# A change to a kernel

A Trainium2 kernel in raw Bass. Each change is traced through the code before it is run; then its result is given, and at the end why.

## The inputs

From the reference program:

~~~python
D_MODEL = 1024
BATCH = 1
SEQ = 256
DEPTH = 2
N_A_LAYERS = DEPTH // 2
N_B_LAYERS = DEPTH - N_A_LAYERS
N_DENSE = (DEPTH + 1) // 2
N_MOE = DEPTH // 2
D_RNN = D_MODEL
RNN_BLOCKS = 8
RNN_BLOCK_W = D_RNN // RNN_BLOCKS
CONV_W = 4
LRU_C = 8.0
HEAD_DIM = 64
N_Q_HEADS = D_MODEL // HEAD_DIM
N_KV_HEADS = 4
GROUP = N_Q_HEADS // N_KV_HEADS
WINDOW = 128
BLOCK = 128
ROPE_THETA = 10000.0
D_FF = 3 * D_MODEL
N_EXPERTS = 8
TOP_K = 2
D_FF_EXPERT = 7 * D_MODEL // 2
EPS = 1e-6
F32 = jnp.float32
kernel_name = "hybrid_rglru_yoco_swa_sink_moe"
~~~

The reference program's inputs, by name, type and shape:

~~~text
x: float32 [1, 256, 1024]
c: float32 [1, 1024]
positions: int32 [1, 256]
ada_w: float32 [2, 1024, 6144]
ada_b: float32 [2, 6144]
mix_norm: float32 [2, 1024]
ffn_norm: float32 [2, 1024]
a_w_in: float32 [1, 1024, 2048]
a_conv_w: float32 [1, 4, 1024]
a_conv_b: float32 [1, 1024]
a_gx_w: float32 [1, 8, 128, 128]
a_gx_b: float32 [1, 1024]
a_ga_w: float32 [1, 8, 128, 128]
a_ga_b: float32 [1, 1024]
a_lambda: float32 [1, 1024]
a_w_out: float32 [1, 1024, 1024]
kv_norm: float32 [1024]
kv_ada_w: float32 [1024, 2048]
kv_ada_b: float32 [2048]
w_kv: float32 [1024, 512]
k_norm: float32 [64]
b_w_q: float32 [1, 1024, 1024]
b_q_norm: float32 [1, 64]
b_sinks: float32 [1, 16]
b_w_o: float32 [1, 1024, 1024]
f_w_gu: float32 [1, 1024, 6144]
f_w_down: float32 [1, 3072, 1024]
m_router: float32 [1, 1024, 8]
m_w_gu: float32 [1, 8, 1024, 7168]
m_w_down: float32 [1, 8, 3584, 1024]
~~~

## The kernel

This version passes the check below. Parts that the changes do not touch are left out, as marked.

~~~python
import math
from contextlib import ExitStack
import concourse.bass as bass
from concourse import mybir
F32 = mybir.dt.float32
I32 = mybir.dt.int32
F32R = mybir.dt.float32r
BF16 = mybir.dt.bfloat16
ALU = mybir.AluOpType
ACT = mybir.ActivationFunctionType
AX = mybir.AxisListType
P = 128
D = 1024
SEQ = 256
KC = D // P
NB = SEQ // P
D_FF = 3 * D
FE = 7 * D // 2
E = 8
HD = 64
# ... lines 21 to 24 left out
CAP = 96
NBLK = -(-SEQ // CAP)
RING = 7
WB = 4
SLOT = 4096
UC = 512
PAIRS_DENSE = D_FF // (2 * P)
TB = 32
# ... lines 33 to 36 left out
SEG = SW // 4
# ... lines 38 to 46 left out
BLOCKS = [TBLKS] + [2 if r < FEW else TBLKS for r in SLOT_RANK]
# ... lines 48 to 51 left out
class Signal:
    def __init__(self, sem):
        self.sem, self.n = sem, 0
    def up(self, ins):
        ins.then_inc(self.sem, 1)
        self.n += 1
def build(nc, x, c, positions, inv_freq, ada_w, ada_b, mix_norm, ffn_norm, a_w_in, a_conv_w, a_conv_b,
# ... lines 59 to 61 left out
    with ctx:
        def sb(name, shape, dt=F32):
            return ctx.enter_context(nc.sbuf_tensor(name, shape, dt))
        def sem(name):
            return ctx.enter_context(nc.semaphore(name))
# ... lines 67 to 79 left out
        ident = sb("ident", [P, P])
        ones = sb("ones", [P, P])
        mean_w = sb("mean_w", [P, P])
        before = sb("before", [P, P], BF16)
# ... lines 84 to 88 left out
        silu = sb("silu", [P, 2, SEQ])
# ... lines 90 to 114 left out
        sums = sb("sums", [P, P])
        psum = ctx.enter_context(nc.psum_tensor("psum", [P, 8, 512], F32))
        bank = [psum[:, i, :] for i in range(8)]
# ... lines 118 to 132 left out
        with ExitStack() as region:
            dhi = shared("dhi", [P, WB, 1024], F32R)
            fh = shared("fh", [P, KC, SEQ], F32R)
            fl = shared("fl", [P, KC, SEQ], F32R)
            dlo = shared("dlo", [P, WB, 1024], F32R)
            gh = shared("gh", [P, 2, 2, SEQ], F32R)
            gl = shared("gl", [P, 2, 2, SEQ], F32R)
# ... lines 140 to 159 left out
        Pb = [part.rearrange("p (b n) -> p b n", b=2) for part in (
# ... lines 161 to 174 left out
        back = silu[:, :, :].rearrange("p b n -> p (b n)")
# ... lines 176 to 204 left out
        ada_rowed = sem("ada_rowed")
        ada_mm = sem("ada_mm")
        row_mm = sem("row_mm")
        row_done = sem("row_done")
        ada_done = sem("ada_done")
# ... lines 210 to 225 left out
        lru_beta = sem("lru_beta")
        mix_done = sem("mix_done")
        fx_ready = sem("fx_ready")
        fh_ready = sem("fh_ready")
        fl_ready = sem("fl_ready")
        dhi_ready = sem("dhi_ready")
        dlo_ready = sem("dlo_ready")
# ... lines 233 to 238 stand in the diff
        rope_d = sem("rope_d")
        qsq_done = sem("qsq_done")
        ss_done = sem("ss_done")
        rq_done = sem("rq_done")
        rope_done = sem("rope_done")
        qk_tp = sem("qk_tp")
        qkT_done = sem("qkT_done")
# ... lines 246 to 362 left out
        def used_up_to(sets, kind, e, t):
            return PER_SET * (sets.index((kind, e, t)) + 1)
        def step_order(pairs):
            for t in range(pairs + 1):
                for part in range(4 if t < pairs else 0):
                    yield t, part
                for part in range(4, 6 if t else 4):
                    yield t - 1, part
        dense_steps = list(step_order(PAIRS_DENSE))
        DSTEPS = len(dense_steps)
        def ada_ops_beside(n):
            ops = KC * ADA_IN_DENSE
            return [(10 + m // KC, m % KC) for m in range(ops * n // DSTEPS, ops * (n + 1) // DSTEPS)]
        def ada_summed_by(t):
            return [v for n, (p, _) in enumerate(dense_steps) for v, k in ada_ops_beside(n)
                    if k == KC - 1 and dense_pair_time(n) == t]
        def ada_events():
            sum_at, turn_at = {}, {}
            for t in range(PAIRS_DENSE):
                n = dense_steps.index((t, 3))
                for i, v in enumerate(ada_summed_by(t)):
                    sum_at[v], turn_at[v] = n + 2 * i, n + 2 * i + 2
            return sum_at, turn_at
        def dense_pair_time(n):
            return next((dense_steps[m][0] for m in range(n + 1, DSTEPS) if dense_steps[m][1] == 0), PAIRS_DENSE)
        def ada_beside(t):
            n = ADA_IN_DENSE
            return range(10 + n * t // PAIRS_DENSE, 10 + n * (t + 1) // PAIRS_DENSE)
        ada_sum_at_step, ada_turn_at_step = ada_events()
        ADA_LATE = [v for v in range(10, 10 + ADA_IN_DENSE) if ada_turn_at_step.get(v, DSTEPS) >= DSTEPS]
        def ada_unit(v):
            w, v0 = (ada_w[0], 0) if v < 12 else (kv_ada_w, 12) if v < 16 else (ada_w[1], 16)
            unit(("ada", v), cols_of(w, (v - v0) * UC), ada_used(v))
        def in_unit(i):
            unit(("in", i), cols_of(a_w_in[0], i * UC), (xb_full if i < 2 else yb_full, 2 * (i % 2) + 2))
        def out_unit(i):
# ... lines 399 to 417 left out
        for t in range(PAIRS_DENSE):
            unit(("gu", t), gate_up_of(f_w_gu[0], D_FF, t), (dlo_ready, dense_steps.index((t, 3)) + 1))
            if t % 2:
                unit(("down", t // 2), down_of(f_w_down[0], t // 2), (dlo_ready, dense_steps.index((t, 5)) + 1))
# ... lines 422 to 456 left out
        def after(eng, sem, v):
            if not isinstance(v, int) or v > 0:
                eng.wait_ge(sem, v)
# ... lines 460 to 473 left out
        def dense_raw(t, part):
            row = part if part < 4 else 2 * (t % 2) + part - 4
            s = full_at[name_of[("gu", t) if part < 4 else ("down", t // 2)]][0]
# ... lines 477 to 481 left out
        gate_banks, up_banks = psum[:, 0:3, :], psum[:, 3:6, :]
        y_banks = psum[:, 6:8, :].rearrange("p b n -> p (b n)")
        listed = rank[:, 2, :, :]
        pieces = [(n, i) for i in range(2) for n in range(NB)]
        picked = lambda e, k: psum[:, 3 + k // 4, (k % 4) * CAP:(k % 4) * CAP + TB * BLOCKS[e]]
        side_bank = lambda T: bank[(0, 1, 6, 7)[T]]
        gate_bank = lambda k: bank[(4, 5)[k % 2]]
# ... lines 489 to 494 stand in the diff
        pos_bank = bank[0][:, 4 * E:7 * E]
        o_half = lambda a: bank[(0, 1, 7, 2)[a // 2]][:, SEQ * (a % 2):SEQ * (a % 2) + SEQ]
        heads_bank = bank[6]
        turned_bank = bank[7]
        CONSTS = 15 + SORTED
        rows = [(pb_rows, 88, c[0]),
                (pa_rows, 0, ada_b[0]), (pa_rows, 48, kv_ada_b), (pa_rows, 64, ada_b[1]),
# ... lines 502 to 508 left out
        def _(sp):
# ... lines 510 to 513 left out
            for u, parts in enumerate(units):
# ... lines 515 to 536 left out
            for s, (kind, e, t) in enumerate(moe_sets):
# ... lines 538 to 542 left out
            for p, (n, i) in enumerate(pieces):
# ... lines 544 to 547 left out
            def job(j, e, blk=0):
                gu = m_w_gu[0][bass.ds(e, 1)].rearrange("o r n -> (o r) n")
                down = m_w_down[0][bass.ds(e, 1)].rearrange("o r n -> (o r) n")
                for s, (kind, _, t) in enumerate(job_sets):
# ... lines 552 to 566 left out
        def _(pool):
            made = Signal(consts)
            def do(ins):
                made.up(ins)
# ... lines 571 to 573 left out
            do(nc.gpsimd.memset(ones[:, :], 1.0))
            do(nc.gpsimd.memset(mean_w[:, :], 1.0 / D))
            do(nc.gpsimd.memset(cpad[:, :, :], 0.0))
            do(nc.gpsimd.affine_select(out=ident[:, :], in_=ones[:, :], compare_op=ALU.is_equal, fill=0.0, base=0,
                                       pattern=[[-1, P]], channel_multiplier=1))
            do(nc.gpsimd.affine_select(out=sums[:, :], in_=ones[:, :], compare_op=ALU.is_gt, fill=0.0, base=0,
                                       pattern=[[1, P]], channel_multiplier=-1))
            do(nc.gpsimd.tensor_copy(before[:, :], sums[:, :]))
            do(nc.gpsimd.tensor_copy(ones_b[:, :], ones[:, :]))
            do(nc.gpsimd.memset(mask[:, :], 0.0))
            for i, (sign, op) in enumerate(((1, ALU.is_ge), (-1, ALU.is_gt), (1, ALU.is_ge))):
# ... lines 585 to 598 left out
        def _(act):
            step = Signal(act_step)
            def then(ins, signal=None):
                s = signal or step
                s.up(ins)
# ... lines 604 to 611 left out
            table(ACT.Silu)
            act.wait_ge(cols_ready, 1)
            cr = Signal(cact_ready)
            then(nc.scalar.activation(cact[:, :], cols[:, CB_C:CB_C + 8], ACT.Silu), cr)
            then(nc.scalar.activation(cpad[:, :, 0], cact[:, :], ACT.Copy), cr)
# ... lines 617 to 634 left out
            def row_out(v):
                act.wait_ge(row_mm, v + 1)
                then(nc.scalar.activation(ada_acc(v), row_bank(v)[:, :], ACT.Copy), rd)
# ... lines 638 to 647 left out
                act.wait_ge(xn_done, k // 2 + 1)
                act.wait_ge(mod_ready, 1)
                then(nc.scalar.activation(H[:, k, :], A[:, k, :], ACT.Identity, scale=aff[:, k:k + 1],
                                          bias=mod[:, k:k + 1]), h_sig)
            table(ACT.Sigmoid)
            gf, ls, bt, yf = Signal(gate_free), Signal(lru_a), Signal(lru_beta), Signal(yb_free)
            def ada_copy(v):
# ... lines 655 to 661 stand in the diff
                    then(nc.scalar.activation(C[:, k, :], side_bank(T)[:, SEQ * (k % 2):SEQ * (k % 2) + SEQ],
                                              ACT.Identity, scale=cols[:, CB_CONVW + 24 + k:CB_CONVW + 25 + k],
                                              bias=cols[:, CB_CONVB + k:CB_CONVB + k + 1]), tp)
            def gate_acts(k):
                act.wait_ge(gate_full, k + 1)
                then(nc.scalar.activation(A[:, k, :], gate_bank(k)[:, 0:SEQ], ACT.Sigmoid,
                                          bias=cols[:, CB_GAB + k:CB_GAB + k + 1]))
# ... lines 669 to 700 left out
            def dense_hi(n):
                t, part = dense_steps[n]
                if part == 0 or (part == 4 and t % 2 == 0):
                    slot, at = full_at[name_of[("gu", t) if part == 0 else ("down", t // 2)]]
                    act.wait_ge(ring_full[slot], at)
                if n >= WB:
                    act.wait_ge(dense_used, n - WB + 1)
                else:
                    act.wait_ge(mix_done, KC)
                nc.scalar.activation(dhi[:, n % WB, :], dense_raw(t, part), ACT.Copy).then_inc(dhi_ready, 1)
            for n in range(WB):
                dense_hi(n)
            norm(1, [])
            for k in range(KC):
                act.wait_ge(fx_ready, k + 1)
                nc.scalar.activation(fh[:, k, :], A[:, k, :], ACT.Copy).then_inc(fh_ready, 1)
            for n, (t, part) in enumerate(dense_steps):
                if n >= WB:
                    dense_hi(n)
                for v, at in ada_sum_at_step.items():
                    if at + WB == n:
                        ada_copy(v)
# ... lines 723 to 734 stand in the diff
            ra = Signal(rope_a)
            act.wait_ge(rope_d, 1)
            then(nc.scalar.activation(sin2[:, :, 32:64], ang[:, :, :], ACT.Sin), ra)
            then(nc.scalar.activation(turn[:, :, :], ang[:, :, :], ACT.Abs), ra)
            then(nc.scalar.activation(cos2[:, :, 0:32], turn[:, :, :], ACT.Sin, scale=-1.0, bias=half_pi[:, 0:1]), ra)
            norm(2, [(H, 16, 48), (C, 24, 64)])
            qs, rq, qk = Signal(qsq_done), Signal(rq_done), Signal(qkT_done)
# ... lines 742 to 755 left out
            def copy_T(T):
# ... lines 757 to 759 left out
                then(nc.scalar.activation(dst[:, c0:c0 + 4, n * P:(n + 1) * P],
                                          turned_bank[:, :].rearrange("p (a n) -> p a n", a=4), ACT.Copy), qk)
# ... lines 762 to 781 left out
            def copy_p(p):
# ... lines 783 to 785 left out
                then(nc.scalar.activation(PT[:, 2 * (p % 2):2 * (p % 2) + 2, :], psum[:, 4:6, 0:3 * P], ACT.Copy), pt)
            exps(0)
            copy_T(4)
            for p in range(NH // 2):
                if p + 1 < NH // 2:
                    exps(p + 1)
                if p == 1:
                    for at, v in enumerate((27, 26)):
                        act.wait_ge(late_mm, at + 1)
                        nc.scalar.activation(late_acc[:, v - 26, :], late_bank(v)[:, :], ACT.Copy).then_inc(late_done, 1)
# ... lines 796 to 803 left out
            for half in range(2):
                act.wait_ge(xrow_tp, half + 1)
                for n in range(NB):
                    then(nc.scalar.activation(squared, xrow_bank(n, half)[:, :], ACT.Square,
                                              accum_out=row_sq[:, n, half:half + 1]), xsq)
# ... lines 809 to 812 left out
            for half in range(2):
                for n in range(NB):
                    then(nc.scalar.activation(htok[:, n, 512 * half:512 * half + 512], xrow_bank(n, half)[:, :],
                                              ACT.Identity, scale=row_rstd[:, n:n + 1]), ht)
            for n in range(NB):
                for half in (1, 0):
                    nc.scalar.activation(acc[:, n, 512 * half:512 * half + 512], xrow_bank(n, half)[:, :],
                                         ACT.Copy).then_inc(xrow_done, 1)
            act.wait_ge(rt_d, 1)
            then(nc.scalar.activation(rts[:, 4, :], rts[:, 3, :], ACT.Exp), Signal(rt_a))
            def take(first):
                for i in range(2):
                    act.wait_ge(xg_mm, first + i)
                    for k in range(4 * i, 4 * i + 4):
                        ins = nc.scalar.activation(xe[:, 0, k, :], bank[6 + i][:, (k % 4) * CAP:(k % 4 + 1) * CAP],
                                                   ACT.Identity, scale=aff[:, 32 + k:33 + k], bias=mod[:, 88 + k:89 + k])
                    ins.then_inc(xe_ready, 1)
            def scale_rows(e):
                act.wait_ge(rows_mm, e)
                for k in range(KC):
                    ins = nc.scalar.activation(xe[:, e % 2, k, 0:TB * BLOCKS[e]], picked(e, k), ACT.Identity,
                                               scale=aff[:, 32 + k:33 + k], bias=mod[:, 88 + k:89 + k])
                ins.then_inc(xe_scaled, 1)
            def copy_turned(e):
                n = TB * BLOCKS[e]
                act.wait_ge(turn_mm, e + 1)
                nc.scalar.activation(selT[0:n, :], bank[5][0:n, 0:SEQ], ACT.Copy).then_inc(turn_set, 1)
            def g2_bias():
                act.dma_start(g2row[:, :], ada_b[1][None, 5 * D:6 * D].to_broadcast([P, D])).then_inc(g2_bias_in, 16)
            def silu_few(q, g_end):
                act.wait_ge(unit_used, g_end)
                after(act, hs_ready, q)
                nc.scalar.activation(sg[:, 0:2, :], gate_banks[:, 0:2, 0:SEG], ACT.Silu).then_inc(silu_ready, 1)
            def silu_of(q, g_end):
                act.wait_ge(unit_used, g_end)
                after(act, hs_ready, q)
                nc.scalar.activation(sg[:, :, :], gate_banks[:, :, 0:SEG], ACT.Silu).then_inc(silu_ready, 1)
            def last_quarter(b, signal):
                return nc.scalar.activation(y[TB * b:TB * b + TB, 768:1024], y_banks[96:128, 256 * b:256 * b + 256],
                                            ACT.Copy).then_inc(signal, 1)
            def y_out(e):
                act.wait_ge(unit_used, used_up_to(moe_sets, "d", e, SUPERS - 1))
                after(act, add_mm, len(pieces) * e)
                if not three[e]:
                    nc.scalar.activation(y[0:CAP_FEW, 512:1024], y_banks[CAP_FEW:P, 0:512], ACT.Copy).then_inc(y_moved, 1)
# ... lines 858 to 862 left out
            for s, (kind, e, t) in enumerate(moe_sets):
# ... lines 864 to 875 left out
            def job(j, e, blk=0):
                take(j * 2 + (3 - 2 * E))
                for s, (kind, _, t) in enumerate(job_sets):
# ... lines 879 to 881 left out
                nc.scalar.activation(y[0:CAP, 0:768], y_banks[0:CAP, 0:768], ACT.Copy).then_inc(y_plain, 1)
# ... lines 883 to 885 left out
                nc.scalar.activation(selT, bank[7][0:CAP, 0:SEQ], ACT.Copy).then_inc(selT_ready, 1)
# ... lines 887 to 889 left out
        def _(dve):
            step = Signal(dve_step)
            v_ = nc.vector
            def then(ins, signal=None):
                s = signal or step
                s.up(ins)
# ... lines 896 to 903 left out
            ad, mr, rw = Signal(ada_done), Signal(mod_ready), Signal(router_w)
# ... lines 905 to 910 left out
            def ada_chunks(v, lo=0, hi=KC):
                for k in range(lo, hi):
                    ada_chunk(v, k)
            def ada_chunk(v, k):
                slot, at = full_at[name_of[("ada", v)]]
                w = ring[slot][:, 0:KC * UC].rearrange("p (k n) -> p k n", k=KC)[:, k, :]
                if k == 0:
                    if v >= 4:
                        dve.wait_ge(ada_mm, v - 3)
                    dve.wait_ge(ring_full[slot], at)
                    then(v_.tensor_scalar(ada_acc(v), w, cact[:, 0:1], None, ALU.mult))
                else:
                    then(v_.scalar_tensor_tensor(out=ada_acc(v), in0=w, scalar=cact[:, k:k + 1], in1=ada_acc(v),
                                                 op0=ALU.mult, op1=ALU.add), asum if k == KC - 1 else None)
            def ada(v):
# ... lines 926 to 932 stand in the diff
                elif v == 5:
                    gate(0, 16)
                elif v == 9:
                    affine(8, 32, CB_FFN, mr)
                elif v == 11:
                    gate(1, 40)
                elif v == 15:
# ... lines 940 to 974 left out
            def angles():
# ... lines 976 to 982 left out
                for part in TWO_PI:
                    then(v_.scalar_tensor_tensor(out=ang[:, :, :], in0=turn[:, :, :], scalar=-part, in1=ang[:, :, :],
# ... lines 985 to 989 left out
            def conv(k):
                half = side_bank(k // 2)[:, SEQ * (k % 2):SEQ * (k % 2) + SEQ]
                dve.wait_ge(tap_done, 2 * (k // 2) + 2)
                for lag in (1, 2, 3):
                    w = cols[:, CB_CONVW + 8 * (3 - lag) + k:CB_CONVW + 8 * (3 - lag) + k + 1]
                    then(v_.scalar_tensor_tensor(out=C[:, k, lag:], in0=half[:, 0:SEQ - lag], scalar=w,
# ... lines 996 to 1034 left out
            def dense_lo(n):
                dve.wait_ge(dhi_ready, n + 1)
                v_.tensor_tensor(dlo[:, n % WB, :], dense_raw(*dense_steps[n]), dhi[:, n % WB, :].bitcast(F32),
# ... lines 1038 to 1051 left out
            for n in range(KC // 2 - 1, WB):
# ... lines 1053 to 1059 left out
            for i in range(4):
# ... lines 1061 to 1065 left out
                for k in (2 * i, 2 * i + 1):
                    dve.wait_ge(fh_ready, k + 1)
                    v_.tensor_tensor(fl[:, k, :], A[:, k, :], fh[:, k, :].bitcast(F32), ALU.subtract).then_inc(fl_ready, 1)
            for n, (t, part) in enumerate(dense_steps):
                if n >= WB:
                    dense_lo(n)
                if n == DSTEPS // 2:
                    angles()
                m = t - 1 if part < 4 else t
# ... lines 1075 to 1085 stand in the diff
                        ada(v)
                for v, k in ada_ops_beside(n):
                    ada_chunk(v, k)
            for v in range(10, 10 + ADA_IN_DENSE):
                if v not in ADA_LATE and ada_turn_at_step[v] + WB + 1 >= DSTEPS:
                    ada(v)
            dve.wait_ge(dense_used, DSTEPS)
            for i in range(4):
# ... lines 1094 to 1101 left out
            for cos_, sin_, gain in ((cosq, sinq, qg), (cos2, sin2, kg)):
                of = lambda lo: gain[:, None, lo:lo + 32].to_broadcast([P, NB, 32])
# ... lines 1104 to 1112 left out
            def qk(T):
# ... lines 1114 to 1130 left out
                ins = v_.tensor_tensor(q_, ps, cs, ALU.mult)
                ins.then_inc(acc_free[a % 2], 1)
# ... lines 1133 to 1151 left out
            def scores(p):
# ... lines 1153 to 1156 left out
                for j in range(2):
                    h = 2 * p + j
                    for c0, c1, i in ((0, P, 0), (P, 3 * P, 1)):
                        ins = v_.tensor_tensor_reduce(out=Pb[p % 3][:, j, c0:c1], in0=score_bank(j)[:, c0:c1],
                                                      in1=mask[:, c0:c1], scale=HD ** -0.5, scalar=sinks[:, h:h + 1],
                                                      op0=ALU.add, op1=ALU.max, accum_out=mx[:, h, i:i + 1])
                then(ins, sce)
# ... lines 1164 to 1166 left out
            def probs(p):
# ... lines 1168 to 1171 left out
                for c0, c1, i in ((0, P, 0), (P, 3 * P, 1)):
                    ins = v_.tensor_tensor(Pb[p % 3][:, :, c0:c1], Pb[p % 3][:, :, c0:c1],
                                           sm[:, pair, i:i + 1].to_broadcast([P, 2, c1 - c0]), ALU.mult)
                then(ins, pns)
# ... lines 1176 to 1231 left out
            def select(g, e, blk):
                after(dve, xg_mm, g * 2)
                for n in range(NB):
                    ins = v_.tensor_scalar(sel[:, n, :], iota[:, blk * CAP:(blk + 1) * CAP],
                                           rt[:, 10, n, bass.ds(e, 1)], rt[:, 11, n, bass.ds(e, 1)],
                                           ALU.is_equal, ALU.mult)
                ins.then_inc(sel_ready, 1)
            def product(q, u_end):
                dve.wait_ge(unit_used, u_end)
                dve.wait_ge(silu_ready, q + 1)
                after(dve, hT_ready, q)
                v_.tensor_tensor(hs[:, :, :], sg[:, :, :], up_banks[:, :, 0:SEG], ALU.mult).then_inc(hs_ready, 1)
            def product_few(q, u_end):
                dve.wait_ge(unit_used, u_end)
                dve.wait_ge(silu_ready, q + 1)
                after(dve, hT_ready, q)
                v_.tensor_tensor(hs[:, 0:2, :], sg[:, 0:2, :], up_banks[:, 0:2, 0:SEG], ALU.mult).then_inc(hs_ready, 1)
            def turn_hidden(t, q):
                dve.wait_ge(hs_ready, q + 1)
                for g in range(4):
                    for j in range(TBLKS):
                        rows_, seg = (j, g) if g < TBLKS else (g, j)
                        ins = v_.transpose(hT[32 * g:32 * g + 32, t % 2, :, TB * j:TB * j + TB],
                                           hs[TB * rows_:TB * rows_ + TB, seg, :].rearrange("p (s i) -> p i s", i=ROWS))
                ins.then_inc(hT_ready, 1)
            def turn_few(t, q):
                dve.wait_ge(hs_ready, q + 1)
                for g in range(4):
                    for j in range(2):
                        r0 = CAP_FEW * (g // 2) + TB * j
                        ins = v_.transpose(hT[32 * g:32 * g + 32, t % 2, :, TB * j:TB * j + TB],
                                           hs[r0:r0 + TB, g % 2, :].rearrange("p (s i) -> p i s", i=ROWS))
                ins.then_inc(hT_ready, 1)
            def g2_out():
                dve.wait_ge(g2_mm, 1)
                dve.wait_ge(g2_bias_in, 16)
                for i in range(2):
                    half = g2row[:, 512 * i:512 * i + 512]
                    v_.scalar_tensor_tensor(out=half, in0=bank[6 + i][:, :], scalar=1.0, in1=half,
# ... lines 1271 to 1301 left out
            def y_scale(e):
                dve.wait_ge(unit_used, used_up_to(moe_sets, "d", e, SUPERS - 1))
                after(dve, add_mm, len(pieces) * e)
# ... lines 1305 to 1308 left out
            def add_rows(e):
                if e == 0:
                    dve.wait_ge(xrow_done, 2 * NB)
                for p, (n, i) in enumerate(pieces):
                    dve.wait_ge(add_mm, len(pieces) * e + p + 1)
                    part = acc[:, n, 512 * i:512 * i + 512]
                    v_.scalar_tensor_tensor(out=part, in0=bank[3 + p][:, :], scalar=tg[:, n, e:e + 1], in1=part,
# ... lines 1316 to 1320 left out
            for s, (kind, e, t) in enumerate(moe_sets):
# ... lines 1322 to 1335 left out
            def job(j, e, blk=0):
                select(j + (1 - E), e, blk)
                for b in range(NB):
                    ins = v_.tensor_scalar(selg[:, b, :], iota[:, blk * CAP:(blk + 1) * CAP],
                                           rt[:, 10, b, bass.ds(e, 1)], rt[:, 9, b, bass.ds(e, 1)],
                                           ALU.is_equal, ALU.mult)
                ins.then_inc(selg_ready, 1)
                for s, (kind, _, t) in enumerate(job_sets):
# ... lines 1344 to 1346 left out
                for n in range(NB):
                    dve.wait_ge(orow_in, j * 32 + (16 * (n + 1) - 32 * E))
                    for i in range(2):
                        dve.wait_ge(back_mm, j * 4 + (2 * n + i + 1 - 4 * E))
                        half = slice(512 * i, 512 * i + 512)
                        then_x(v_.tensor_tensor(back, bank[(2, 3, 6, 7)[2 * n + i]][:, :], g2row[:, half], ALU.mult),
                               j * 4 + (2 * n + i + 1 - 4 * E))
                        v_.tensor_tensor(orow[:, half], orow[:, half], back, ALU.add).then_inc(orow_done, 1)
                        dve.wait_ge(orow_done, j * 4 + (2 * n + i + 1 - 4 * E))
                dve.wait_ge(orow_out, j * 32 + (32 - 32 * E))
            def then_x(ins, at):
                ins.then_inc(orow_mul, 1)
# ... lines 1359 to 1361 left out
        def _(pe):
            mm = nc.tensor.matmul
            def transposed(dst, src, i=ident):
                return nc.tensor.transpose(dst, src, i)
            half_ones = ones[:, :].bitcast(BF16)[:, None, :].to_broadcast([P, 2, 2 * P])
            def keep_clock(b, times):
                for _ in range(times):
                    mm(b, ident[:, :].bitcast(BF16)[:, 0:P], half_ones, start=True, stop=True)
# ... lines 1370 to 1372 left out
            transposed(bank[5][:, 0:P], pa_rows[:, :], ident[:, :])
            transposed(bank[5][:, P:P + NB_ROWS], pb_rows[0:NB_ROWS, :], ident[0:NB_ROWS, 0:NB_ROWS]).then_inc(par_tp, 1)
            pe.wait_ge(x_in, 16)
            for i in range(4):
                for a in range(2):
                    for n in range(NB):
                        last = transposed(bank[(0, 1, 6, 7)[i]][:, (2 * a + n) * P:(2 * a + n + 1) * P],
                                          xin[:, n, (2 * i + a) * P:(2 * i + a + 1) * P], ident[:, :])
# ... lines 1381 to 1394 left out
            def stats(q, pairs=range(4)):
                for i in pairs:
                    pe.wait_ge(sq_done, 4 * q + i + 1)
                    for k in (2 * i, 2 * i + 1):
                        last = mm(stat_bank(q)[:, 0:SEQ], mean_w[:, :], B[:, k, :], start=k == 0, stop=k == KC - 1)
                if k == KC - 1:
                    last.then_inc(stat_mm, 1)
            def ada_as_row(v):
                w = columns(("ada", v))
                for k in range(KC):
                    j = 32 * (k % 4)
                    last = mm(row_bank(v)[j:j + 32, :], cpad[:, k, :], w[:, k, :], start=k < 4, stop=k >= 4)
                last.then_inc(row_mm, 1)
            def ada(v):
                if v >= 2:
                    pe.wait_ge(ada_done, v - 1)
                if v < ADA_ROWS:
                    pe.wait_ge(row_done, v + 1)
                else:
                    pe.wait_ge(ada_sum, ada_sum_at(v))
                for i in range(UC // P):
                    last = mm(ada_bank(v)[:, i:i + 1], ada_acc(v)[:, i * P:(i + 1) * P], ones[:, 0:1],
                              start=True, stop=True)
                last.then_inc(ada_mm, 1)
            def ada_sums(v):
# ... lines 1420 to 1431 stand in the diff
            keep_clock(bank[5][:, :], 4)
            ada(0)
            ada_as_row(1)
            keep_clock(bank[5][:, :], 4)
            ada(1)
            keep_clock(bank[5][:, :], 4)
            pe.wait_ge(row_done, 1)
            ada_as_row(2)
# ... lines 1440 to 1447 left out
            def in_products(T, k, a, **how):
                w = columns(("in", T // 2))
                i = 2 * (T % 2) + a
                return mm(side_bank(T % 4)[:, SEQ * a:SEQ * a + SEQ], w[:, k, i * P:(i + 1) * P], H[:, k, :], **how)
# ... lines 1452 to 1469 left out
            def gates(k):
# ... lines 1471 to 1474 left out
                mm(gate_bank(k)[:, 0:SEQ], w[:, k * P:(k + 1) * P], C[:, k, :], start=True, stop=True)
                mm(gate_bank(k)[:, SEQ:2 * SEQ], w[:, 1024 + k * P:1024 + (k + 1) * P], C[:, k, :], start=True,
                   stop=True).then_inc(gate_full, 1)
            def mix_out(a, k):
                w = columns(("out", a // 4))
                i = a % 4
                return mm(out_half(a), w[:, k, i * P:(i + 1) * P], C[:, k, :], start=k == 0 and a % 2 == 0,
# ... lines 1482 to 1514 left out
                    last.then_inc(out_full, 1)
                if a % 2 and a > 2:
                    stats(1, [a // 2 - 1])
            stats(1, [3])
            keep_clock(bank[2][:, :], 12)
            def stationary_split(o, w, xs, start, stop):
                hi, lo = dhi[:, w[0], w[1]:w[1] + P], dlo[:, w[0], w[1]:w[1] + P]
# ... lines 1522 to 1530 stand in the diff
                if part < 4:
                    for a in range(2):
# ... lines 1533 to 1542 stand in the diff
                        last = stationary_split(bank[4 + k // 2][:, SEQ * (k % 2):SEQ * (k % 2) + SEQ], (n % WB, P * k),
                                                (gh[:, t % 2, i, :], gl[:, t % 2, i, :]),
                                                t == 0 and i == 0 and k % 2 == 0, t == PAIRS_DENSE - 1 and i == 1)
                last.then_inc(dense_used, 1)
                for v, at in ada_turn_at_step.items():
                    if at == n:
                        ada_turn(v)
                for v, at in ada_sum_at_step.items():
# ... lines 1551 to 1559 left out
            for n in range(NB):
                T, b = acc_bank()
                for k in range(KC):
                    if n == 0:
                        pe.wait_ge(h_done, 8 + k + 1)
                    last = mm(b[:, :], H[:, k, n * P:(n + 1) * P], w_kv_[:, k, :], start=k == 0, stop=k == KC - 1)
                last.then_inc(acc_full[T % 2], 1)
            def to_T(T):
# ... lines 1568 to 1570 left out
                for i in range(4):
                    src = (kdup[:, T, :, :, :].rearrange("p h t d -> p (h t d)") if T < 2 else qw[:, T % 2, :])
                    last = transposed(turned_bank[:, i * P:(i + 1) * P], src[:, i * P:(i + 1) * P], ident[:, :])
# ... lines 1574 to 1576 left out
            def q_products(T, ks):
                w, n = columns(("q", T // 2 - 1)), T % 2
                for k in ks:
                    last = mm(bank[T % 2][:, :], C[:, k, n * P:(n + 1) * P], w[:, k, :], start=k == 0, stop=k == KC - 1)
                if k == KC - 1:
                    last.then_inc(acc_full[T % 2], 1)
            def scores(p):
# ... lines 1584 to 1587 left out
                for j in range(2):
                    lo = HD * j
                    mm(score_bank(j)[:, 0:P], B[lo:lo + HD, p, 0:P], kT[lo:lo + HD, g, 0:P], start=True, stop=True)
                for j in range(2):
                    lo = HD * j
                    last = mm(score_bank(j)[:, P:3 * P], B[lo:lo + HD, p, P:2 * P], kT[lo:lo + HD, g, :], start=True,
                              stop=True)
                last.then_inc(sc_mm, 1)
            def probs_T(p):
# ... lines 1597 to 1599 left out
                for j in range(2):
                    for i in range(3):
                        last = transposed(bank[4 + j][:, i * P:(i + 1) * P], Pb[p % 3][:, j, i * P:(i + 1) * P],
                                          ident[:, :])
                last.then_inc(pT_mm, 1)
            def values(p):
# ... lines 1606 to 1612 left out
                for j in range(2):
                    o = heads_bank[HD * j:HD * j + HD, :]
                    p_ = PT[:, 2 * (p % 2) + j, :]
                    mm(o[:, 0:P], v0, p_[:, 0:P], start=True, stop=True)
                    mm(o[:, P:2 * P], v0, p_[:, P:2 * P], start=True, stop=False)
                    last = mm(o[:, P:2 * P], v1, p_[:, 2 * P:3 * P], start=False, stop=True)
                last.then_inc(pv_mm, 1)
            def late_rows(v):
                w = columns(("ada", v))
                for k in range(KC):
                    j = 32 * (k % 4)
                    last = mm(late_bank(v)[j:j + 32, :], cpad_late[:, k, :], w[:, k, :], start=k < 4, stop=k >= 4)
                last.then_inc(late_mm, 1)
            def o_products(k, blocks):
                pe.wait_ge(o_evac, k + 1)
                for a in blocks:
                    w = columns(("o", a // 4))
                    last = mm(o_half(a), w[:, k, (a % 4) * P:(a % 4 + 1) * P], A[:, k, :],
# ... lines 1631 to 1640 left out
            for k in range(KC):
                last = mm(heads_bank[:, 0:E], mod[:, 88 + k:89 + k].to_broadcast([P, P]), rt_w[:, k, :],
# ... lines 1643 to 1685 left out
            for i in range(4):
                pe.wait_ge(x_new, 12 + i + 1)
                for k in (2 * i, 2 * i + 1):
                    for n in range(NB):
                        last = transposed(xrow_bank(n, k // 4)[:, (k % 4) * P:(k % 4 + 1) * P],
                                          xT[:, k, n * P:(n + 1) * P], ident[:, :])
# ... lines 1692 to 1694 left out
            for k in range(KC):
                for n in range(NB):
                    last = mm(bank[0][:, n * E:(n + 1) * E], xT[:, k, n * P:(n + 1) * P], rt_aff[:, k, :],
# ... lines 1698 to 1701 left out
            mm(pos_bank[:, 0:E], before[:, :], mskb[:, 0:E], start=True, stop=True)
            mm(pos_bank[:, E:2 * E], before[:, :], mskb[:, E:2 * E], start=True, stop=False)
            mm(pos_bank[:, E:2 * E], ones_b[:, :], mskb[:, 0:E], start=False, stop=True)
            mm(pos_bank[:, 2 * E:3 * E], ones_b[:, :], mskb[:, 0:E], start=True, stop=False)
            mm(pos_bank[:, 2 * E:3 * E], ones_b[:, :], mskb[:, E:2 * E], start=False, stop=True).then_inc(pos_mm, 1)
            keep_clock(bank[2][:, :], 3)
            pe.wait_ge(ht_done, 4)
            def gather(g):
                pe.wait_ge(sel_ready, g + 1)
                for k in range(KC):
                    for n in range(NB):
                        last = mm(bank[6 + k // 4][:, (k % 4) * CAP:(k % 4 + 1) * CAP],
# ... lines 1714 to 1716 left out
            def g2_rows():
                pe.wait_ge(late_done, 2)
                for i in range(2):
                    last = mm(bank[6 + i][:, :], ones[:, :], late_acc[:, i, :], start=True, stop=True)
                last.then_inc(g2_mm, 1)
            def turn_pick(e):
                rows_of = TB * BLOCKS[e]
                pe.wait_ge(pick_ready, NB * E)
                for n in range(NB):
                    last = transposed(bank[5][0:rows_of, n * P:(n + 1) * P], pick[:, n, e, 0:rows_of], ident[:, :])
                last.then_inc(turn_mm, 1)
            def add_rows_of(e):
# ... lines 1729 to 1732 left out
                for p, (n, i) in enumerate(pieces):
                    if n == 0:
                        pe.wait_ge(y_ready, 2 * e + i + 1)
                    mm(bank[3 + p][:, :], selT[0:rows_of, n * P:(n + 1) * P], y[0:rows_of, 512 * i:512 * i + 512],
                       start=True, stop=True).then_inc(add_mm, 1)
            def pick_rows(e):
                pe.wait_ge(pick_ready, NB * (e + 1))
                for k in range(KC):
                    for n in range(NB):
                        last = mm(picked(e, k), htok[:, n, k * P:(k + 1) * P], pick[:, n, e, 0:TB * BLOCKS[e]],
                                  start=n == 0, stop=n == NB - 1)
                last.then_inc(rows_mm, 1)
            def in_step(banks, b, k, w, few=False):
                first, last = k == 0, k == KC - 1
                block = lambda n: xe[:, b, k, TB * n:TB * n + TB]
                for seg in range(2 if few else TBLKS):
                    for g in range(4):
# ... lines 1750 to 1753 left out
                        ins = mm(banks[TB * g:TB * g + TB, seg, 0:SEG], block(n), w[:, c0:c0 + SEG], start=first,
                                 stop=last, skip_group_check=True)
                return ins
# ... lines 1757 to 1761 left out
            def down_step(t, i, raw, few=False):
                begins, last = t == 0 and i == 0, t == SUPERS - 1 and i == ROWS - 1
                for g, o0, n, b, c0 in y_pieces(few):
                    q0 = (D * i + c0) // 256
                    whole = n == 256 or q0 // 7 == (q0 + 1) // 7
                    for part in range(1 if whole else 2):
                        size = n if whole else 256
                        at = D * i + c0 + 256 * part
                        ins = mm(y_banks[TB * g:TB * g + TB, o0 + 256 * part:o0 + 256 * part + size],
                                 hT[:, t % 2, i, TB * b:TB * b + TB], raw(at // SW)[:, at % SW:at % SW + size],
                                 start=begins and part == 0 and o0 in (0, 512), stop=last, skip_group_check=True)
                return ins
# ... lines 1774 to 1776 left out
            for s, (kind, e, t) in enumerate(moe_sets):
                q, n0, few = SUPERS * e + t, PER_SET * s, not three[e]
                if kind == "g":
                    after(pe, silu_ready, q)
# ... lines 1781 to 1785 left out
                elif kind == "u":
                    after(pe, hs_ready, q)
# ... lines 1788 to 1821 left out
            def job(j, e, blk=0):
# ... lines 1823 to 1826 left out
                for s, (kind, _, t) in enumerate(job_sets):
# ... lines 1828 to 1850 left out
                for b in range(NB):
                    last = transposed(bank[7][0:CAP, b * P:(b + 1) * P], selg[:, b, :], ident[:, :])
                last.then_inc(selT_mm, 1)
                pe.wait_ge(selT_ready, j + (1 - E))
                for n in range(NB):
                    for i in range(2):
                        mm(bank[(2, 3, 6, 7)[2 * n + i]][:, :], selT[:, n * P:(n + 1) * P],
# ... lines 1858 to 1879 left out
~~~

## The check

Each version is built for the chip and then run in the instruction-level simulator with its race detector on. The run must end, and the outputs must be finite and agree with the reference within bounds. A version can fail by a data race, a semaphore race, a deadlock, NaN or inf, wrong values, a read of memory that it has not written, or a refusal by the build. The simulator fills memory that was never written with NaN and refuses most reads of bytes that still belong to an earlier tile. The race detector takes semaphore waits and drains, with what follows from them, as order. Queue order serves between TensorE's matmuls and transposes, except in the row-tile case below; on another engine it does not order a compute instruction's write after an earlier compute instruction's read, whatever the distance. It also counts as data races, when nothing orders them, two engines on one PSUM bank and 32-partition quadrant, reads included; two matmuls from different row tiles of one tiling mode into one bank and quadrant; and two Pool instructions in which different Q7 cores both read or both write the same 16 partitions, the cores being counted from each operand's start partition. A wait on an engine's compute instruction covers its earlier compute instructions. Most reads of SBUF or PSUM bytes last written under another tensor's name are refused, padding included.

## Change 1, to the kernel above

~~~diff
--- before.py
+++ after.py
@@ -233,6 +233,7 @@
         dense_used = sem("dense_used")
         silu_done = sem("silu_done")
         hid_done = sem("hid_done")
+        hid_turned = sem("hid_turned")
         gh_ready = sem("gh_ready")
         gl_ready = sem("gl_ready")
         rope_a = sem("rope_a")
@@ -489,6 +490,8 @@
         out_half = lambda a: bank[(4, 5, 0, 1)[a // 2]][:, SEQ * (a % 2):SEQ * (a % 2) + SEQ]
         stat_bank = lambda q: bank[6 if q == 1 else 4]
         ada_bank = lambda v: bank[2 + v % 2]
+        late_sums = lambda v: bank[2][:, 2 * P * (v % 2):2 * P * (v % 2) + 2 * P]
+        hid_bank = bank[3].rearrange("p (i n) -> p i n", i=2)
         row_bank = lambda v: bank[6 + v % 2]
         score_bank = lambda j: bank[2 + j]
         xrow_bank = lambda n, half: bank[((3, 1), (4, 5))[n][half]]
@@ -655,7 +658,7 @@
                 act.wait_ge(ada_rows, v - 9)
                 if v > 10:
                     act.wait_ge(ada_mm, v)
-                nc.scalar.activation(sums[:, :], bank[2 + v % 2][:, 0:P], ACT.Copy).then_inc(ada_rowed, 1)
+                nc.scalar.activation(sums[:, :], late_sums(v)[:, 0:P], ACT.Copy).then_inc(ada_rowed, 1)
             def first_tap(T):
                 act.wait_ge(xb_full, T + 1)
                 for k in (2 * T, 2 * T + 1):
@@ -723,12 +726,12 @@
                 m = t - 1 if part < 4 else t
                 if (part == 0 and t) or (m == PAIRS_DENSE - 1 and part == 4):
                     act.wait_ge(dense_used, dense_steps.index((m, 3)) + 1)
-                    after(act, gl_ready, m)
+                    after(act, hid_turned, m)
                     for i in range(2):
-                        nc.scalar.activation(silu[:, i, :], bank[i][:, 0:SEQ], ACT.Silu).then_inc(silu_done, 1)
+                        nc.scalar.activation(silu[:, i, :], bank[i][:, 0:2 * P], ACT.Silu).then_inc(silu_done, 1)
                 if (part == 1 and t) or (m == PAIRS_DENSE - 1 and part == 4):
-                    act.wait_ge(hid_done, m + 1)
-                    nc.scalar.activation(gh[:, m % 2, :, :], silu[:, :, :], ACT.Copy).then_inc(gh_ready, 1)
+                    act.wait_ge(hid_turned, m + 1)
+                    nc.scalar.activation(gh[:, m % 2, :, :], hid_bank, ACT.Copy).then_inc(gh_ready, 1)
             for v in range(10, 10 + ADA_IN_DENSE):
                 if v not in ADA_LATE and ada_sum_at_step[v] + WB >= DSTEPS:
                     ada_copy(v)
@@ -926,7 +929,7 @@
                 dve.wait_ge(ada_mm, v + 1)
                 total = ada_bank(v)[:, 0:4]
                 if v in TURNED:
-                    total = bank[2 + v % 2][:, P:2 * P].rearrange("p (j m) -> p j m", m=32)[:, :, 0]
+                    total = late_sums(v)[:, P:2 * P].rearrange("p (j m) -> p j m", m=32)[:, :, 0]
                 then(v_.tensor_tensor(mod[:, 4 * v:4 * v + 4], total, cols[:, 4 * v:4 * v + 4], ALU.add), ad)
                 if v == 3:
                     affine(0, 8, CA_MIX, mr)
@@ -1075,11 +1078,11 @@
                 if (part == 0 and t) or (m == PAIRS_DENSE - 1 and part == 4):
                     for i in range(2):
                         dve.wait_ge(silu_done, 2 * m + i + 1)
-                        ins = v_.tensor_tensor(silu[:, i, :], silu[:, i, :], bank[i][:, SEQ:2 * SEQ], ALU.mult)
+                        ins = v_.tensor_tensor(silu[:, i, :], silu[:, i, :], bank[i][:, 2 * P:4 * P], ALU.mult)
                     ins.then_inc(hid_done, 1)
                 if (part == 1 and t) or (m == PAIRS_DENSE - 1 and part == 4):
                     dve.wait_ge(gh_ready, m + 1)
-                    v_.tensor_tensor(gl[:, m % 2, :, :], silu[:, :, :], gh[:, m % 2, :, :].bitcast(F32),
+                    v_.tensor_tensor(gl[:, m % 2, :, :], hid_bank, gh[:, m % 2, :, :].bitcast(F32),
                                      ALU.subtract).then_inc(gl_ready, 1)
                 for v, at in ada_turn_at_step.items():
                     if at + WB + 1 == n:
@@ -1420,12 +1423,12 @@
                 pe.wait_ge(ada_done, v - 1)
                 pe.wait_ge(ada_sum, ada_sum_at(v))
                 for j in range(4):
-                    last = mm(bank[2 + v % 2][32 * j:32 * j + 32, 0:P], ones[:, 0:32],
+                    last = mm(late_sums(v)[32 * j:32 * j + 32, 0:P], ones[:, 0:32],
                               ada_acc(v)[:, j * P:(j + 1) * P], start=True, stop=True)
                 last.then_inc(ada_rows, 1)
             def ada_turn(v):
                 pe.wait_ge(ada_rowed, v - 9)
-                transposed(bank[2 + v % 2][:, P:2 * P], sums[:, :], ident[:, :]).then_inc(ada_mm, 1)
+                transposed(late_sums(v)[:, P:2 * P], sums[:, :], ident[:, :]).then_inc(ada_mm, 1)
             stats(0)
             pe.wait_ge(cact_ready, 2)
             ada_as_row(0)
@@ -1522,9 +1525,23 @@
                 mm(o, hi, xs[0], start=start, stop=False, skip_group_check=True)
                 mm(o, hi, xs[1], start=False, stop=False, skip_group_check=True)
                 return mm(o, lo, xs[0], start=False, stop=stop, skip_group_check=True)
+            def turn_hid(t):
+                pe.wait_ge(hid_done, t + 1)
+                after(pe, gl_ready, t)
+                for i in range(2):
+                    for n in range(NB):
+                        last = transposed(hid_bank[:, i, n * P:(n + 1) * P], silu[:, n, i * P:(i + 1) * P], ident[:, :])
+                last.then_inc(hid_turned, 1)
+            def moving_split(o, x, w, start, stop):
+                hi, lo = dhi[:, w[0], w[1]:w[1] + 4 * P], dlo[:, w[0], w[1]:w[1] + 4 * P]
+                mm(o, x[0], hi, start=start, stop=False)
+                mm(o, x[0], lo, start=False, stop=False)
+                return mm(o, x[1], hi, start=False, stop=stop)
             for n, (t, part) in enumerate(dense_steps):
                 if part == 0 and t:
-                    pe.wait_ge(hid_done, t)
+                    turn_hid(t - 1)
+                if t == PAIRS_DENSE - 1 and part == 4:
+                    turn_hid(t)
                 if part == 4:
                     pe.wait_ge(gl_ready, t + 1)
                 pe.wait_ge(dlo_ready, n + 1)
@@ -1533,10 +1550,9 @@
                         k = 2 * part + a
                         if t == 0:
                             pe.wait_ge(fl_ready, k + 1)
-                        for c in range(4):
-                            half, i = c // 2, c % 2
-                            last = stationary_split(bank[i][:, SEQ * half:SEQ * (half + 1)], (n % WB, 512 * a + P * c),
-                                                    (fh[:, k, :], fl[:, k, :]), k == 0 and half == 0, k == KC - 1)
+                        for b in range(NB):
+                            last = moving_split(bank[b][:, :], (fh[:, k, b * P:(b + 1) * P], fl[:, k, b * P:(b + 1) * P]),
+                                                (n % WB, 512 * a), k == 0, k == KC - 1)
                 else:
                     i = part - 4
                     for k in range(KC):
~~~

### Trace

1. The hunks in order.
 - A new semaphore `hid_turned`.
 - `late_sums(v)` is half of bank 2, chosen by `v % 2`. `hid_bank` is bank 3 seen as [P, 2, 256].
 - ACT `ada_copy` reads `late_sums(v)[:, 0:P]` instead of `bank[2 + v % 2]`.
 - ACT silu waits `hid_turned` instead of `gl_ready`, and reads columns 0:256 of banks 0 and 1. The `gh` copy waits `hid_turned` and reads `hid_bank`.
 - DVE `ada(v)` reads `late_sums(v)[:, P:2 * P]` for `TURNED` values.
 - DVE multiplies by columns 256:512. `gl` takes `hid_bank` as its first input.
 - PE `ada_sums` and `ada_turn` write `late_sums(v)`.
 - New `turn_hid` and `moving_split`. The `hid_done` wait at part 0 moves into `turn_hid`, with a last call at (11, 4).
 - Gate and up products have tokens on partitions and weights moving, 512 columns per bank.

2. Layout of the new products. Old chunk c had `half = c // 2, i = c % 2`, so the 512 weight columns are gate 0, gate 1, up 0, up 1. Bank b now holds 128 tokens by those columns: gate in 0:256, up in 256:512. `silu[:, b, :]` is token rows by 256 features. `turn_hid` writes `hid_bank[:, i, n*P:]` from `silu[:, n, i*P:]` transposed, which is feature by token, the [P, 2, SEQ] layout that `gh` and `gl` need. Values agree.

3. Accumulation. `start` is true only on the `hi` product with k = 0, over the whole 2 KiB bank. Later matmuls use `start=False`, and `stop` is set on the last product of k = 7. The Trainium skill's PSUM page has `first_mm` clear the bank's `has_written` bits and overwrite, then the rest add. One group per bank, so nothing is lost. 512 fp32 columns fit one bank.

4. Does the silu/transposition cycle hang? PE at (t, 0) waits `hid_done >= t`. DVE makes it in its iteration (t, 0), after `dense_lo` there, which needs `dense_hi`, which needs the PE step four earlier. For t = 1 that is step 4 needing step 0. ACT silu needs step (0, 3), already done. The `gh` copy in ACT iteration (t, 1) needs `hid_turned`, raised at the head of PE step (t, 0). For t = 11 the last call stands at (11, 4), ahead of `gl_ready >= 12`. Every wait has an earlier producer.

5. Reuse of `silu`, banks 0, 1 and 3. ACT rewrites `silu` for pair m after `hid_turned >= m`, so the transposes of m-1 have read it. PE restarts banks 0 and 1 after `hid_done`, which follows both readers. PE rewrites `hid_bank` after `gl_ready >= t`, and `gl` itself waits on `gh`, so both bank-3 readers are finished. This loop is ordered by `after(pe, gl_ready, t)`.

6. Do two values v now meet in bank 2? Formerly v and v+1 lay in banks 2 and 3, and `pe.wait_ge(ada_done, v - 1)` releases `ada_sums(v)` once `ada(v - 2)` is done. That wait covers the same half, but not the neighbour `ada(v - 1)`, whose half now sits in the same bank and the same four quadrants.

7. Timing of the steps. `dense_steps` has 4 + 66 + 2 = 72 entries, and (t, 3) is index 6t + 1 for t >= 1. `sum_at` is 6t + 1 + 2i, `turn_at` is two later. DVE runs `ada(v)` in iteration `turn_at + WB + 1`, that is turn + 5. It follows `dense_lo(turn + 5)`, hence `dense_hi(turn + 5)`, hence `dense_used` of PE step turn + 1. It precedes `dense_lo(turn + 6)`. So the step waits place the DVE read after PE step turn + 1 and before PE step turn + 6; whatever PE does at the ends of steps turn + 2 to turn + 5 is unordered with it by these.

8. Gap d between sums of v and v+1.
 - d = 2: the sums at step turn are safe, but `ada_turn(v + 1)` comes at turn + 2, in the open range.
 - d = 4: `ada_sums(v + 1)` comes at turn + 2, open.
 - d = 6: it comes at turn + 4, open.
 - d >= 8: ordered.

9. Which d occurs? `ADA_IN_DENSE` is in a line left out. `norm(2, [(H, 16, 48), (C, 24, 64)])` follows the dense phase directly and takes modulation columns at 48 and 64, columns of v = 12 and v = 16 onward, so about ten values from v = 10 belong to this phase. With ten, 80 chunk operations run over 72 steps. v = 10 ends at DVE step 7, and v = 11 at step 14. The next part-0 steps are 10 (t = 2) and 16 (t = 3). Sums fall at 13 and 19: d = 6. A larger count only makes gaps of 2, 4 and 6 more frequent.

10. Run v = 10, 11. Sums of 10 at PE step 13, turn at 15, DVE `ada(10)` in iteration 20, released by PE step 16. PE `ada_sums(11)` is issued after step 19, writing `late_sums(11)[..., 0:P]`, bank 2 columns 256:384 on all four quadrants. DVE reads bank 2 columns 128:256 with stride 32. `ada_sums(11)` waits `ada_done >= 10`, met by `ada(9)`. Its `ada_sum` wait is met by DVE's chunk at iteration 14. Step 19's `dlo_ready >= 20` covers DVE through `dense_lo(19)`, before iteration 20.

11. Could another wait close it? `hid_done` and `gl_ready` come from DVE iterations (t, 0) and (t, 1), no later than the PE step that waits on them. `ada_rowed` comes from ACT, whose `ada_copy(11)` waits `ada_mm >= 11`, raised by PE's own turn of 10, not by DVE's read. None carries `ada(10)` to PE. Disjoint columns do not help: the Trainium skill's PSUM page says two engines in one bank and quadrant collide at different addresses too. The same pair of values also lets ACT's `ada_copy(11)` meet DVE's read of bank 2.

12. New operands: fp32 transposes of `silu` through `ident` write fp32 PSUM; DVE `gl` has one PSUM input and one SBUF input; ACT reads PSUM. All legal. Bytes in `hid_bank` are written whole by four transposes before `gh` reads.

13. Forecast. The dense rearrangement looks correct and free of deadlock. Folding the alternating modulation sums into bank 2 loses the bank separation that `ada_done >= v - 1` relied on, leaving a PE write against a DVE read of one bank unordered. The unseen `ADA_IN_DENSE` is the only escape, and it would need gaps of eight or more steps throughout. A data race is expected first.

Verdict before the run: it fails with a data race (chance of passing: 13 in 100).

### Result

The version failed with a data race.

~~~text
PsumBankConflict: PSUM bank conflict (core 0): DVE READ(psum) and the earlier PE WRITE(psum) both use PSUM bank 2, partitions 0-31, and nothing orders them: the earlier instruction is PE instruction #652 and engine DVE is only synchronized with PE instructions through #639.
Prior Instruction I-6986 :  PE Matmult wait:S[ada_rowed]>=2 out=[dt.float32@psum_set+1408:[[4096, 128], [1, 128]]] in=[dt.float32@ident_set:[[128, 128], [1, 128]], dt.float32@sums_set:[[128, 128], [1, 128]]] start_tensor_calc=True stop_tensor_calc=True is_transpose=True tile_size=(128, 128) tile_position=(0, 0)  update:S[ada_mm]++1
Current Instruction I-4480 : DVE TensorTensor wait:S[ada_mm]>=11 out=[dt.float32@mod_set+40:[[112, 128], [1, 4]]] in=[dt.float32@psum_set+1152:[[4096, 128], [32, 4]], dt.float32@cols_set+40:[[224, 128], [1, 4]]] op=AluOpType.add  update:S[ada_done]++1
~~~

## Trying a fix

Step 8's `d = 2` case: PE #652 is `ada_turn(11)`, at +1408; DVE I-4480 is `ada(10)`, at +1152. Both lie in bank 2 (floats 1024 to 1535). The 12 matmuls between #639 and #652 are likely step turn + 2. `late_sums` put neighbouring values together.

~~~diff
--- before.py
+++ after.py
@@ -491,5 +491,5 @@
         stat_bank = lambda q: bank[6 if q == 1 else 4]
         ada_bank = lambda v: bank[2 + v % 2]
-        late_sums = lambda v: bank[2][:, 2 * P * (v % 2):2 * P * (v % 2) + 2 * P]
+        late_sums = lambda v: bank[2 + (v % 2 if v in ADA_LATE else 0)][:, 2 * P * (v % 2):2 * P * (v % 2) + 2 * P]
         hid_bank = bank[3].rearrange("p (i n) -> p i n", i=2)
         row_bank = lambda v: bank[6 + v % 2]
@@ -722,5 +722,5 @@
                     dense_hi(n)
                 for v, at in ada_sum_at_step.items():
-                    if at + WB == n:
+                    if at + WB - 1 == n:
                         ada_copy(v)
                 m = t - 1 if part < 4 else t
@@ -734,5 +734,5 @@
                     nc.scalar.activation(gh[:, m % 2, :, :], hid_bank, ACT.Copy).then_inc(gh_ready, 1)
             for v in range(10, 10 + ADA_IN_DENSE):
-                if v not in ADA_LATE and ada_sum_at_step[v] + WB >= DSTEPS:
+                if v not in ADA_LATE and ada_sum_at_step[v] + WB - 1 >= DSTEPS:
                     ada_copy(v)
             ra = Signal(rope_a)
@@ -1086,11 +1086,8 @@
                                      ALU.subtract).then_inc(gl_ready, 1)
                 for v, at in ada_turn_at_step.items():
-                    if at + WB + 1 == n:
+                    if at == n:
                         ada(v)
                 for v, k in ada_ops_beside(n):
                     ada_chunk(v, k)
-            for v in range(10, 10 + ADA_IN_DENSE):
-                if v not in ADA_LATE and ada_turn_at_step[v] + WB + 1 >= DSTEPS:
-                    ada(v)
             dve.wait_ge(dense_used, DSTEPS)
             for i in range(4):
@@ -1411,5 +1408,5 @@
             def ada(v):
                 if v >= 2:
-                    pe.wait_ge(ada_done, v - 1)
+                    pe.wait_ge(ada_done, v if v in ADA_LATE[:1] else v - 1)
                 if v < ADA_ROWS:
                     pe.wait_ge(row_done, v + 1)
@@ -1421,5 +1418,5 @@
                 last.then_inc(ada_mm, 1)
             def ada_sums(v):
-                pe.wait_ge(ada_done, v - 1)
+                pe.wait_ge(ada_done, v - 1 if v in ADA_LATE[1:] else v)
                 pe.wait_ge(ada_sum, ada_sum_at(v))
                 for j in range(4):
~~~

`ada_done >= v` finishes `ada(v - 1)` before bank 2 is rewritten. At d = 2 that wait alone would deadlock, so DVE runs `ada(v)` in iteration `turn_at`. ACT copies one iteration earlier, before the `gh` wait of (11, 4), where a sum at step 67 would otherwise deadlock. Late values keep their former banks. The risk lies in left-out lines: the late calls, ring releases and later users of bank 2. Chance of passing: 72 in 100.

The patched version passed the check.

The pass bears out `ada_done >= v` together with the earlier `ada(v)` and `ada_copy`; the patched version was not run on a chip. It cures the fault. PE now holds the sums of v for DVE's `ada(v - 1)`, giving up that overlap. Of the late values only the odd ones leave bank 2, for bank 3; the even ones stay in it. The wait in PE's `ada(v)` and the late banks guess at left-out lines; the hang at step 67 does too. No run tested a hunk alone.

## Why change 1 failed

The Trainium skill's PSUM page decides it: two engines in one bank and quadrant collide even at disjoint columns, with `PSUM_COLLISION` and wrong data. A chip is exposed whenever they overlap. Before the change v = 11 used bank 3, so `pe.wait_ge(ada_done, v - 1)` was enough: the value before last was the previous user of the bank.

The trace in hindsight. The cause is right; steps 6 to 8 decided it.

- Step 9, "Sums fall at 13 and 19: d = 6": the gap is 2. "About ten" was a guess at the left-out `ADA_IN_DENSE`; 15 (v = 10 to 24, with 25 to 27 handled later) likely fits and gives sums at 13 and 15.
- Step 10, "`ada_sums(11)` is issued after step 19": at gap 2 it follows step 15, which is ordered before the DVE read. The reported PE write is `ada_turn(11)`, after step 17. The chunk "at iteration 14" rests on the same guess of ten; with 15 it is iteration 9.
- Step 4, "Every wait has an earlier producer", and step 13, "free of deadlock": with 15 values this likely fails for v = 22, whose sums follow step 67 and whose turn follows step 69. That turn waits for ACT's copy in iteration 71, behind the `gh` copy of iteration 70, which waits for `turn_hid` at the head of PE step 70. No run showed this hang; the patched version makes the copy in iteration 70, ahead of `gh`.

Step 11's last sentence, that `ada_copy(11)` can meet DVE's read of bank 2, is false at gap 2. ACT runs `ada_copy(11)` six iterations after the step of the sums of 10, and DVE runs `ada(10)` in the seventh, behind a `dhi_ready` wait on the `dense_hi` that ACT issues after that copy. At gaps of 4 or 6 the two reads would be unordered, and the patched version's wait on `ada_done` covers that too.

To carry over. When per-value PSUM results that alternated between two banks are folded into halves of one bank, recheck that each wait covers the neighbouring value's last reader, not just the previous user of the same columns, and that the schedule leaves room for the stronger wait.
